# A change to a kernel

A Trainium2 kernel in raw Bass. Each change is traced through the code before it is run; then its result is given, and at the end why.

## The inputs

From the reference program:

~~~python
D_MODEL = 1024
BATCH = 1
SEQ = 512
DEPTH = 2
DEC_BATCH = 8
DEC_SEQ = 16
PAST_LEN = 1024
CHUNK = 64
A_HEADS = 16
A_HEAD_DIM = 64
A_WIDTH = A_HEADS * A_HEAD_DIM
A_DECAY_RANK = 64
A_ICLR_RANK = 64
A_GATE_RANK = 128
A_COLS = 3 * A_WIDTH + A_DECAY_RANK + A_ICLR_RANK + A_GATE_RANK
A_GN_EPS = 64e-5
B_HEADS = 4
B_KEY_DIM = 256
B_VAL_DIM = 512
B_QK_WIDTH = B_HEADS * B_KEY_DIM
B_V_WIDTH = B_HEADS * B_VAL_DIM
B_COLS = 2 * B_QK_WIDTH + 2 * B_V_WIDTH
GATE_COLS = 2 * D_MODEL
IN_COLS = A_COLS + B_COLS + GATE_COLS
FFN_HIDDEN = 4 * D_MODEL
ROPE_BASE = 10000.0
NORM_EPS = 1e-6
kernel_name = 'hybrid_rwkv7_retention_streaming_encoder_step'
_drawn_inputs = setup_inputs
def setup_inputs(seed: int = 0) -> dict:
    key = jax.random.key(seed)
    ks = jax.random.split(key, 32)
    f32 = jnp.float32
    def nrm(i, shape, scale):
        return jax.random.normal(ks[i], shape, f32) * scale
    return {
        'x_prompt': nrm(0, (BATCH, SEQ, D_MODEL), 1.0),
        'x_sample': nrm(1, (DEC_BATCH, DEC_SEQ, D_MODEL), 1.0),
        'state_shift': nrm(2, (DEPTH, DEC_BATCH, A_COLS), 1.0),
        'state_rwkv': nrm(3, (DEPTH, DEC_BATCH, A_HEADS, A_HEAD_DIM, A_HEAD_DIM), 0.3),
        'state_ret': nrm(4, (DEPTH, DEC_BATCH, B_HEADS, B_KEY_DIM, B_VAL_DIM), 0.3),
        'c_prompt': nrm(5, (BATCH, D_MODEL), 1.0),
        'c_sample': nrm(6, (DEC_BATCH, D_MODEL), 1.0),
        'ada_w': nrm(7, (DEPTH, D_MODEL, 6 * D_MODEL), 0.5 * D_MODEL ** -0.5),
        'ada_b': nrm(8, (DEPTH, 6 * D_MODEL), 0.02),
        'norm_pre': 1.0 + nrm(9, (DEPTH, 2, D_MODEL), 0.02),
        'norm_post': 1.0 + nrm(10, (DEPTH, 2, D_MODEL), 0.02),
        'w_in': nrm(11, (DEPTH, D_MODEL, IN_COLS), D_MODEL ** -0.5),
        'a_mu': jax.random.uniform(ks[12], (DEPTH, A_COLS), f32, 0.0, 1.0),
        'a_w0': jax.random.uniform(ks[13], (DEPTH, A_WIDTH), f32, -6.0, -1.0),
        'a_w2': nrm(14, (DEPTH, A_DECAY_RANK, A_WIDTH), 0.1),
        'a_a0': nrm(15, (DEPTH, A_WIDTH), 0.1),
        'a_a2': nrm(16, (DEPTH, A_ICLR_RANK, A_WIDTH), 0.5 * A_ICLR_RANK ** -0.5),
        'a_g2': nrm(17, (DEPTH, A_GATE_RANK, A_WIDTH), A_GATE_RANK ** -0.5),
        'a_kk': 0.85 + nrm(18, (DEPTH, A_WIDTH), 0.05),
        'a_ka': 1.0 + nrm(19, (DEPTH, A_WIDTH), 0.05),
        'a_rk': nrm(20, (DEPTH, A_HEADS, A_HEAD_DIM), 0.1),
        'a_ln_w': 1.0 + nrm(21, (DEPTH, A_WIDTH), 0.02),
        'a_ln_b': nrm(22, (DEPTH, A_WIDTH), 0.02),
        'w_branch_a': nrm(23, (DEPTH, A_WIDTH, D_MODEL), A_WIDTH ** -0.5),
        'w_branch_b': nrm(24, (DEPTH, B_V_WIDTH, D_MODEL), B_V_WIDTH ** -0.5),
        'w_out': nrm(25, (DEPTH, D_MODEL, D_MODEL), D_MODEL ** -0.5),
        'w_ffn_up': nrm(26, (DEPTH, D_MODEL, FFN_HIDDEN), D_MODEL ** -0.5),
        'w_ffn_down': nrm(27, (DEPTH, FFN_HIDDEN, D_MODEL), FFN_HIDDEN ** -0.5),
    }
def setup_inputs(seed=0):
    import zlib
    import numpy as np
    out = dict(_drawn_inputs(seed))
    spreads = {}
    factors = {'norm_post': 4.794, 'a_ln_w': 8.0, 'a_ln_b': 8.0}
    for name, (base, spread) in spreads.items():
        noise = np.random.default_rng([zlib.crc32(name.encode()), seed]).standard_normal(out[name].shape)
        drawn = base * np.exp(spread * noise) if base else spread * noise
        out[name] = __import__('jax').numpy.asarray(drawn.astype(out[name].dtype))
    for name, factor in factors.items():
        out[name] = (out[name] * factor).astype(out[name].dtype)
    return out
~~~

## The kernel

This version passes the check below. Parts that the changes do not touch are left out, as marked.

~~~python
import numpy as np
import concourse.bass as bass
from concourse import mybir
from contextlib import ExitStack
F32 = mybir.dt.float32
F32R = mybir.dt.float32r
ACT = mybir.ActivationFunctionType
ALU = mybir.AluOpType
D = 1024
DEPTH = 2
SEQ, DEC_B, DEC_T, PAST = 512, 8, 16, 1024
TOK = SEQ + DEC_B * DEC_T
HALF = TOK // 2
NBLK = TOK // 128
PB = SEQ // 128
KD = D // 128
A_COLS, B_COLS = 3328, 6144
A_T = A_COLS // 128
# ... lines 19 to 21 left out
LEVELS = 7
S_LEVELS = 4
EPS, GN_EPS = 1e-6, 64e-5
NSTREAM = 1 + DEC_B
SCR = 20508
# ... lines 27 to 52 left out
    for lv in range(LEVELS):
# ... lines 54 to 104 left out
def jobs_of_layer():
# ... lines 106 to 112 left out
    jobs.append(("gate0", 8, 8, "a"))
    for h in range(RH):
        jobs.append((f"g{h}", 2, 8, "a"))
        jobs.append((f"bb{h}", 8, 4, "v"))
    jobs.append(("out", 8, 8, "v"))
    for f in range(8):
        jobs.append((f"up{f}", 4, 8, "a"))
# ... lines 120 to 129 left out
def rw_groups(lv):
    return (0, 1, 2) if lv < S_LEVELS else (0, 1)
RET_PE = ["tr"] + [f"s{b}" for b in range(NBLK)] + ["sp"] + [f"ss{b}" for b in range(DEC_B)] + ["rn"]
RET_VE = ["rope", "ks"] + [f"p{b}" for b in range(NBLK)] + ["qx"] + [f"ss{b}" for b in range(DEC_B)] + ["var", "y", "split"]
RET_AC = [f"v{b}" for b in range(NBLK)] + ["k", "sp", "y", "ysq", "sd", "hi"]
def rw_pe():
    out = ["wi", "ss", "bs"] + [f"t{b}" for b in range(NBLK)] + [f"s{j}" for j in range(2 * NBLK)] + ["z"]
# ... lines 137 to 143 stand in the diff
    return out + ["spo", "su", "y", "snew", "sout", "gn1", "gate", "gn2"]
def rw_ve():
    out = ["mix", "sq", "rk", "bo", "ea", "abkr"] + [f"s{j}" for j in range(2 * NBLK)] + ["lti", "x0.0", "x0.1", "x0.2"]
    for lv in range(1, LEVELS):
        out += [f"T{lv}.{g}" for g in rw_groups(lv)]
    for c in range(PB):
        out += [f"ss{c}"] * (c > 0) + [f"u{c}", f"new{c}"]
    return out + ["wm", "smask", "su", "snew", "yc", "var", "y", "split"]
# ... lines 152 to 159 stand in the diff
    out = []
    for j in range(5):
        out += [f"hx{tag}.{j}"] * (j < 4) + [f"h{tag}.{j - 1}"] * (j > 0)
    return out
def count_marks(head, rw, ba, ret, tail):
    out = []
    for l in range(DEPTH):
        out += [(l, n) for n in head(l)]
        for p in range(PAIRS):
            out += [(l, "rw", p, n) for n in rw]
        for h in range(RH):
            out += [(l, "rt", h, n) for n in ret]
        out += [(l, n) for n in tail(l)]
# ... lines 173 to 179 stand in the diff
                       lambda l: ["mg0", "mg1", "ms0", "mg2", "ms1", "mg3", "ms2", "ms3", "varm"] + four("xm") + ["x1", "var1"] + pre_marks("1") + ["varf"] + four("xf") + ["x2"])
def marks_ac():
    return count_marks(lambda l: ["silu", "par", "ct"] + [f"x{b}" for b in range(NBLK)] * (l == 0) + ["mod"] + four("sq0") + ["sd0"] + four("hi0") + ["lora"],
                       rw_ac(), 0, RET_AC,
                       lambda l: ["mh0", "mh1", "mh2", "mh3", "nsh"] + four("sqm") + ["sdm"] + four("sq1") + ["sd1"] + four("hi1") + four("sqf") + ["sdf"] + [f"o{b}" for b in range(NBLK)] * (l == DEPTH - 1))
def build(nc, io, outs, scratch):
    START, FREED_BY, KT = number_jobs()
    TILES = len(FREED_BY)
    PEV, VEV, ACV = marks_pe(), marks_ve(), marks_ac()
    def freed(g, by):
        return FREED_BY[:g].count(by)
    with ExitStack() as ctx:
        def sb(name, cols, dt=F32):
            return ctx.enter_context(nc.sbuf_tensor(name, [128, cols], dt))
        def sem(name):
            return ctx.enter_context(nc.semaphore(name))
        h_hi, h_lo = sb("h_hi", KD * TOK, F32R), sb("h_lo", KD * TOK, F32R)
# ... lines 197 to 199 left out
        par = sb("par", 162)
        mod = sb("mod", 48 * NSTREAM)
        mulp = sb("mulp", 4 * 8 * NSTREAM)
        nsh = sb("nsh", A_T * NSTREAM)
        psh = sb("psh", A_T * DEC_B)
        lw = sb("lw", 2 * D)
        acc = sb("acc", KD * TOK)
        scr = sb("scr", SCR)
        ps = ctx.enter_context(nc.psum_tensor("ps", [128, 8, 512], F32))
# ... lines 209 to 215 left out
        MOD = mod[:].rearrange("p (t s) -> p t s", s=NSTREAM)
        MUL = mulp[:].rearrange("p (w t s) -> p w t s", w=4, s=NSTREAM)
        NSH = nsh[:].rearrange("p (t s) -> p t s", s=NSTREAM)
        PSH = psh[:].rearrange("p (t s) -> p t s", s=DEC_B)
        P_ADA, P_PRE, P_POST, P_MU = 0, 48, 64, 80
        P_W0, P_A0, P_KK, P_KA, P_RK, P_LW, P_LB = (106 + 8 * i for i in range(7))
        def cut(at, cols, n=None):
            v = scr[:, at:at + cols]
            return (v.rearrange("p (t n) -> p t n", n=n) if n else v), at + cols
        X, at = cut(0, KD * TOK, TOK)
        S1, at = cut(at, KD * TOK, TOK)
        AW, _ = cut(at, 2 * 4096)
        XR, at2 = cut(at, NBLK * D, D)
# ... lines 229 to 236 stand in the diff
        RKVZ, at = cut(at, 3 * TOK, TOK)
        r_b, k_b, v_b = RKVZ[:, 0], RKVZ[:, 1], RKVZ[:, 2]
        ic, at = cut(at, TOK)
# ... lines 240 to 245 left out
        RM, _ = cut(at - 2 * TOK, 1024, 128)
        x_at = at
        ATR, at = cut(at, NBLK * 512, 512)
        XM, _ = cut(x_at, 2 * NBLK * 128, 128)
        XTM, _ = cut(x_at + 2 * NBLK * 128, 2 * NBLK * 128, 128)
        BKM, _ = cut(x_at, 2048, 128)
        lt_at = at
        LTI, at = cut(at, 2 * NBLK * 128, 128)
        TNS, _ = cut(lt_at, 1024, 128)
        WM, _ = cut(lt_at, 1024, 128)
        ak_at = at
        AKT, at = cut(at, 2 * NBLK * 128, 128)
        STS, _ = cut(ak_at, 1024, 128)
# ... lines 259 to 261 left out
        S, at = cut(at, 128)
# ... lines 263 to 270 left out
        ZT, _ = cut(SCR - 2 * TOK, 2 * TOK, TOK)
        Z_, U0, WT, U = (b.rearrange("p (t n) -> p t n", n=128) for b in (k_b, ic, kk, v_b))
        yb = cu
        T1 = AKT
        QKV, at = cut(0, 8 * TOK, TOK)
        Y4 = QKV[:, 4:8]
        VG, _ = cut(4 * TOK, 8 * TOK, TOK)
# ... lines 278 to 286 left out
        assert at <= SCR - 2 * TOK, at
        RT1, _ = cut(12 * TOK, 2 * TOK, TOK)
        KS = lw[:].rearrange("p (b k n) -> p b k n", b=DEC_B, n=128)
# ... lines 290 to 296 stand in the diff
        pe_mark, ve_mark, ac_mark = sem("pe_mark"), sem("ve_mark"), sem("ac_mark")
        ve_order, ac_order = sem("ve_order"), sem("ac_order")
        w_in = [sem("w_in0"), sem("w_in1")]
        hi_done, lo_done, mm_done = sem("hi_done"), sem("lo_done"), sem("mm_done")
        psum_read_a, psum_read_v = sem("psum_read_a"), sem("psum_read_v")
        tmp_used, relu_done, sq_done, up_sq = sem("tmp_used"), sem("relu_done"), sem("sq_done"), sem("up_sq")
        const_in, par_in, ada_in, x_in, ret_in, rw_in, lw_in, m_in, x_back = (
            sem("const_in"), sem("par_in"), [sem("ada_in0"), sem("ada_in1")], sem("x_in"), sem("ret_in"), sem("rw_in"),
# ... lines 305 to 310 stand in the diff
            sem("x_out"), sem("m_out"), sem("rw_out"), sem("sh_out"), sem("y_out"), sem("kp_out"))
        zero_done = sem("zero_done")
        def halves(a):
# ... lines 314 to 316 left out
        w_in_v = io["w_in"].rearrange("l (k p) (c n) -> l c p k n", p=128, n=128)
        up_v = io["w_ffn_up"].rearrange("l (k p) (c n) -> l c p k n", p=128, n=128)
        down_v = io["w_ffn_down"].rearrange("l (f k p) (c n) -> l f c p k n", p=128, k=4, n=128)
        ba_v = io["w_branch_a"].rearrange("l (f k p) (c n) -> l f c p k n", p=128, k=4, n=128)
        bb_v = io["w_branch_b"].rearrange("l (f k p) (c n) -> l f c p k n", p=128, k=4, n=128)
        out_v = io["w_out"].rearrange("l (k p) (c n) -> l c p k n", p=128, n=128)
        ada_v = io["ada_w"].rearrange("l (k p) (c n) -> l c p k n", p=128, n=512)
        def weight_of(l, name, i):
# ... lines 325 to 328 left out
            if name == "gate0":
# ... lines 330 to 342 left out
        def job_tiles(eng, l, name, tile, peel=0):
            g0 = START[l, name]
# ... lines 345 to 363 left out
        def wait_mark(eng, which, *key):
            s_, v_ = {"pe": (pe_mark, PEV), "ve": (ve_mark, VEV), "ac": (ac_mark, ACV)}[which]
            eng.wait_ge(s_, v_[key])
        @block.sync
        def _(sp):
            def load_tile(l, name):
                kt = dict((j[0], j[2]) for j in jobs_of_layer())[name]
                def tile(g, i, s):
                    if isinstance(g, int) and g - 4 in spilled:
                        f, place = spilled[g - 4]
                        sp.wait_ge(psum_read_a, freed(g - 3, "a"))
                        sp.dma_start(scratch["z"][place], ZT[:, f % 2]).then_inc(z_out[f % 2], 16)
                    if not isinstance(g, int) or g >= 2:
                        sp.wait_ge(lo_done, g - 1)
                    sp.dma_start(WR[:, s, 0:kt], weight_of(l, name, i)).then_inc(w_in[s], 16)
                job_tiles(sp, l, name, tile, 4 if name[0] == "b" else 2)
            spilled = {}
            for l in range(DEPTH):
                for p in range(PAIRS):
                    for i, (g, place, _) in enumerate(filler(l, p)):
                        spilled[g] = (spill_number(l, p, i), place)
                for h in range(RH):
# ... lines 386 to 394 stand in the diff
                        sp.wait_ge(ada_used, m - 1)
                    sp.dma_start(AW[:, 4096 * (n % 2):4096 * (n % 2) + 4096].rearrange("p (k n) -> p k n", k=8), ada_v[l, n]
                                 ).then_inc(ada_in[n % 2], 16)
                for name, *_ in jobs_of_layer()[1:]:
                    load_tile(l, name)
        @block.gpsimd
# ... lines 401 to 409 stand in the diff
                    src = io[nm][l]
# ... lines 411 to 425 stand in the diff
                wait_mark(po, "ve", l, "h0.3")
                po.wait_ge(x_out, 16 * (l + 1))
                po.memset(SN, 0.0).then_inc(zero_done, 1)
                po.wait_ge(zero_done, l + 1)
                for p in range(PAIRS):
# ... lines 431 to 438 left out
                    for q in range(2):
                        sl = slice(64 * q, 64 * q + 64)
                        po.dma_start(SN[sl, :, sl], io["state_rwkv"][l, :, 2 * p + q].rearrange("b v k -> v b k")).then_inc(rw_in, 16)
# ... lines 442 to 448 left out
                po.dma_start(C2[:, 0:2 * TOK], io["const2"][:, 0:2 * TOK]).then_inc(ret_in, 16)
                def queries_and_keys(h):
# ... lines 451 to 454 left out
                    for a, src, n in HEAD_CONSTS:
                        po.dma_start(C2[:, 2 * TOK + a:2 * TOK + a + n], io["const2"][:, src + n * h:src + n * (h + 1)]).then_inc(ret_in, 16)
                queries_and_keys(0)
                for h in range(RH):
# ... lines 459 to 461 left out
                    if h == 0:
                        po.wait_ge(tmp_used, 40 * l + 8)
                        po.dma_start(scratch["m"], ACC).then_inc(m_out, 16)
                    for b in range(DEC_B + 1):
                        n = 8 * (RH * l + h) + b
                        if b < DEC_B:
                            if n >= 3:
                                po.wait_ge(sr_out[n % 3], 16 * (n // 3))
                            po.dma_start(SR[:, n % 3].rearrange("p (k v) -> p k v", k=2),
                                         io["state_ret"][l, b, h].rearrange("(k p) v -> p k v", p=128)).then_inc(sr_in[n % 3], 16)
# ... lines 472 to 475 left out
                    wait_mark(po, "ac", l, "rt", h, "sp")
# ... lines 477 to 487 left out
                for t in range(KD):
                    po.wait_ge(psum_read_v, freed(START[l, f"bb{RH - 1}"] + t, "v"))
                    po.dma_start(MS[:, t], scratch["m"][:, t]).then_inc(m_in, 16)
                    po.dma_start(G1[:, t], scratch["z"][SPILLED - 8 + t]).then_inc(m_in, 16)
                wait_mark(po, "ve", l, "mg3")
                po.dma_start(X, scratch["x"]).then_inc(x_back, 16)
                wait_mark(po, "ac", l, "nsh")
                po.dma_start(outs[2][l], NSR[0:1, :]).then_inc(sh_out, 16)
                po.dma_start(outs[5][l], NSR[1:NSTREAM, :]).then_inc(sh_out, 16)
            for b in range(NBLK):
                wait_mark(po, "ac", DEPTH - 1, f"o{b}")
                dst = outs[0][0, 128 * b:128 * b + 128] if b < PB else outs[1].rearrange("b t n -> (b t) n")
                po.dma_start(dst, XR[:, b]).then_inc(y_out, 16)
            po.wait_ge(y_out, 16 * NBLK)
            po.wait_ge(sh_out, 32 * DEPTH)
        @block.tensor
        def _(pe):
            mark_n = [0]
            def mark(ins, *key):
                mark_n[0] += 1
                assert PEV[key] == mark_n[0], (key, mark_n)
                ins.then_inc(pe_mark, 1)
            def mm(out, lhsT, rhs, start=True, stop=True):
                return pe.matmul(out, lhsT, rhs, start=start, stop=stop, skip_group_check=True)
# ... lines 512 to 525 stand in the diff
                            last = mm(ps[:, 2 * s + hf, 0:HALF], w[:, s, k], x[:, k, HALF * hf:HALF * hf + HALF],
                                      start=(k == 0 and n_ == 0), stop=(k == kt - 1 and n_ == 2))
                    return last
                if parts:
                    pe.wait_ge(lo_done, g0 + 2)
                    for j, part in enumerate(parts):
                        wait_mark(pe, "ve", *part)
                        for t in range(2):
                            for k in (2 * j, 2 * j + 1):
                                last = step((g0 + t) % 2, k)
                            if j == len(parts) - 1:
                                last.then_inc(mm_done, 1)
                def tile(g, i, s):
                    if parts and isinstance(i, int) and i < 2:
                        return
# ... lines 541 to 554 stand in the diff
                        last = mm(ps[:, bank + hf, 0:HALF], mat, src[:, i, HALF * hf:HALF * hf + HALF], i == 0, i == n - 1)
                return last
            def rwkv(l, p):
                W = lambda e, n: wait_mark(pe, e, l, "rw", p, n)
                M = lambda ins, n: mark(ins, l, "rw", p, n)
                tiles_ = filler(l, p)
                def quarter(i, q):
                    g = tiles_[i][0]
                    if q == 0:
                        pe.wait_ge(lo_done, g + 1)
                        psum_clear(g)
                    for k in (2 * q, 2 * q + 1):
                        for n_, (w, x) in enumerate(((WH, H[0]), (WH, H[1]), (WL, H[0]))):
                            for hf in range(2):
                                last = mm(ps[:, hf, 0:HALF], w[:, g % 2, k], x[:, k, HALF * hf:HALF * hf + HALF],
# ... lines 570 to 573 left out
                if p % 4 == 0:
                    psum_clear(START[l, f"z{p}"])
# ... lines 576 to 578 left out
                for hf in range(2):
                    mm(ps[:, 2 + hf, 0:HALF], lw[0:64, ch], ZL[0:64, 0, HALF * hf:HALF * hf + HALF])
# ... lines 581 to 601 left out
                for j in range(2 * NBLK):
# ... lines 603 to 607 left out
                    M(mm(ps[:, (2, 3, 6, 7)[j % 4], :], w[:, 128 * b:128 * b + 128], ATR[:, b]), f"s{j}")
# ... lines 609 to 613 left out
                for m in range(2 * NBLK):
                    last = mm(flat(5, 128 * m, 128), AKT[:, m], TOKB[:, 4 * (m // 2) + 3])
# ... lines 616 to 618 left out
                for g in range(3):
                    for m in range(4 * g, min(4 * g + 4, 2 * NBLK)):
                        last = tr(ps[:, 2 + g, 128 * (m % 4):128 * (m % 4) + 128], LTI[:, m])
                    M(last, f"lt{g}")
                W("ac", "z")
                tb, xb_ = (2, 3, 4), (5, 6, 7)
                for lv in range(1, LEVELS):
                    for g in rw_groups(lv):
                        if lv == 1:
                            W("ve", f"x0.{g}")
                        else:
                            W("ac", f"XT{lv - 1}.{g}")
                        for m in range(4 * g, min(4 * g + 4, 2 * NBLK)):
                            last = mm(ps[:, tb[g], 128 * (m % 4):128 * (m % 4) + 128], LTI[:, m], XM[:, m])
                        M(last, f"T{lv}.{g}")
# ... lines 634 to 642 stand in the diff
                    point(f"lb{lv}")
                W("ac", f"XT{S_LEVELS - 1}.2")
                for g in (0, 1):
                    W("ac", f"XT{LEVELS - 1}.{g}")
                for m in range(2 * NBLK):
                    b, q = m // 2, m % 2
                    mm(flat(2, 128 * m, 128), XTM[:, m], Z_[:, b])
                    last = mm(flat(5, 128 * b, 128)[64 * q:64 * q + 64], TOKB[:, 4 * b, 64 * q:64 * q + 64], XTM[:, m])
# ... lines 651 to 654 left out
                for b in range(DEC_B):
                    last = tr(flat(2, 128 * b, 128), SN[:, b])
                M(last, "sT")
                def own_terms(bank, c0, b, first):
                    for q in range(2):
                        sl, o = slice(64 * q, 64 * q + 64), ps[64 * q:64 * q + 64, bank, c0:c0 + 128]
                        mm(o, U[:, b, sl], BRT[:, 2 * b + q], first, False)
                        last = mm(o, TOKB[:, 4 * b + 3, sl], KRT[:, 2 * b + q], False, True)
                    return last
                for c in range(PB):
                    t = slice(128 * c, 128 * c + 128)
                    if c:
                        W("ve", f"ss{c}")
                        M(mm(ps[:, 4, 0:128], WT[:, c], SS), f"u{c}")
# ... lines 669 to 708 left out
            def retention(l, h):
# ... lines 710 to 740 left out
                for v in range(4):
                    mm(ps[:, 4, 128 * v:128 * v + 128], VT[:, PB, 128 * v:128 * v + 128], PT[:, 1280:1408], v == 0, False)
                W("ve", "ks")
                W("ve", "qx")
                W("ac", "sp")
                for b in range(DEC_B):
                    n = 8 * (RH * l + h) + b
                    pe.wait_ge(sr_in[n % 3], 16 * (n // 3 + 1))
                    for v in range(4):
                        for k in range(2):
                            c = 512 * k + 128 * v
                            mm(ps[:, 4, 128 * v:128 * v + 128], SR[:, n % 3, c:c + 128], QX[:, k, b], False, b == DEC_B - 1 and k == 1)
                    if b:
                        W("ve", f"ss{b - 1}")
                    for k in range(2):
                        last = mm(ps[:, 5 + k, :], KS[:, b, k], VT[:, PB])
# ... lines 757 to 760 left out
            def norm_sums(l, name, wait, src):
                for j in range(4):
                    wait_mark(pe, "ac", l, f"{wait}.{j}")
                    for i in (2 * j, 2 * j + 1):
                        for hf in range(2):
                            last = mm(ps[:, hf, 0:HALF], ones, src[:, i, HALF * hf:HALF * hf + HALF], i == 0, i == KD - 1)
# ... lines 767 to 779 stand in the diff
                    last = tr(ps[:, 2, NSTREAM * k:NSTREAM * k + NSTREAM], CR[0:NSTREAM, 128 * k:128 * k + 128])
                mark(last, l, "ct")
                if l == 0:
                    pe.wait_ge(x_in, 32)
                    wait_mark(pe, "ac", l, "par")
                    wait_mark(pe, "ac", l, "ct")
                    for b in range(NBLK):
                        if b == 4:
                            wait_mark(pe, "ac", l, "x0")
                        for k in range(KD):
                            last = tr(ps[:, 2 * (b % 4) + k // 4, 128 * (k % 4):128 * (k % 4) + 128], XR[:, b, 128 * k:128 * k + 128])
                        mark(last, l, f"x{b}")
                    wait_mark(pe, "ac", l, "x4")
                wait_mark(pe, "ac", l, "par")
                wait_mark(pe, "ac", l, "ct")
                for n in range(13):
                    m = 12 * l + n
                    if n < 12:
# ... lines 798 to 801 left out
                        for k in range(KD):
                            last = mm(ps[0:NSTREAM, 5 + n % 2, :], CT[:, k], a[:, k], k == 0, k == KD - 1)
                        last.then_inc(ada_used, 1)
                    if n:
                        pe.wait_ge(ada_row, m)
                        for j in range(4):
# ... lines 808 to 813 stand in the diff
                wait_mark(pe, "ac", l, "lora")
                pe.wait_ge(lw_in, 48 * (l + 1))
                for p in range(PAIRS):
# ... lines 817 to 820 left out
                gemm(l, "gate0")
                for h in range(RH):
# ... lines 823 to 825 left out
                    gemm(l, f"bb{h}")
                gemm(l, "out", [(l, f"ms{j}") for j in range(4)])
                psum_clear(START[l, "up0"])
                for t in range(A_T):
                    last = tr(ps[0:NSTREAM, t // 4, 128 * (t % 4):128 * (t % 4) + 128], NSH[:, t])
                mark(last, l, "nsh")
                wait_mark(pe, "ac", l, "nsh")
                norm_sums(l, "mix", "sqm", ACC)
                wait_mark(pe, "ve", l, "varm")
# ... lines 835 to 841 stand in the diff
            wait_mark(pe, "ve", DEPTH - 1, "x2")
            for b in range(NBLK):
                if b == 4:
                    wait_mark(pe, "ac", DEPTH - 1, "o0")
                for k in range(KD):
                    last = tr(ps[:, 2 * (b % 4) + k // 4, 128 * (k % 4):128 * (k % 4) + 128], X[:, k, 128 * b:128 * b + 128])
                mark(last, DEPTH - 1, f"o{b}")
        @block.scalar
        def _(ac):
            mark_n, order_n = [0], [0]
            def do(out, in_, f=ACT.Copy, **kw):
                order_n[0] += 1
                ac.activation(out, in_, f, **kw).then_inc(ac_order, 1)
                ac.wait_ge(ac_order, order_n[0])
            def mark(*key):
                mark_n[0] += 1
                assert ACV[key] == mark_n[0], (key, mark_n)
                ac.sem_inc(ac_mark, 1)
            def split(g, s, kt):
                ac.wait_ge(w_in[s], (g - s) * 8 + 16)
                if not isinstance(g, int) or g >= 2:
                    ac.wait_ge(mm_done, g - 1)
                ac.activation(WH[:, s, 0:kt], WR[:, s, 0:kt], ACT.Copy).then_inc(hi_done, 1)
            def gemm(l, name):
                g0, n, kt = START[l, name], *next((j[1], j[2]) for j in jobs_of_layer() if j[0] == name)
                t0 = 40 * l + (8 + 4 * int(name[2:]) if name[:2] == "up" else 0)
                def tile(g, i, s):
                    par_ = i % 2 if isinstance(i, int) else (s - g0) % 2
                    if FREED_BY[g0] == "a":
                        ac.wait_ge(mm_done, g + 1)
                        src = two_banks(2 * s)
                        if name == "lora":
                            ac.activation(halves(ZL[:, i]), src, ACT.Copy).then_inc(psum_read_a, 1)
                        elif name.startswith("rkv"):
                            ac.activation(halves(RKVZ[:, i]), src, ACT.Copy).then_inc(psum_read_a, 1)
                        elif name == "gate0":
                            if not isinstance(i, int) or i >= 2:
                                ac.wait_ge(tmp_used, i + (t0 - 1))
                            ac.activation(halves(ZT[:, par_]), src, ACT.Sigmoid).then_inc(psum_read_a, 1)
                        else:
                            ac.wait_ge(tmp_used, i + (t0 - 1))
                            ac.activation(halves(TM[:, par_]), src, ACT.Relu).then_inc(psum_read_a, 1)
                            ac.wait_ge(psum_read_a, freed(g, "a") + 1)
                            ac.activation(R[0][:, i], TM[:, par_], ACT.Square).then_inc(up_sq, 1)
                job_tail(l, name, tile)
            def job_tail(l, name, tile):
                g0 = START[l, name]
# ... lines 889 to 899 left out
            def job_tiles_ve(eng, l, name, tile):
                g0 = START[l, name]
# ... lines 902 to 934 left out
            def rwkv(l, p):
# ... lines 936 to 939 left out
                def beside(i, q):
                    if q == 3:
                        g, _, gate = tiles_[i]
# ... lines 943 to 946 left out
                        ac.activation(halves(ZT[:, f % 2]), two_banks(0), ACT.Silu if gate else ACT.Copy).then_inc(psum_read_a, 1)
# ... lines 948 to 979 left out
                point("lti")
                for lv in range(1, LEVELS):
# ... lines 982 to 990 stand in the diff
                    point(f"lb{lv}")
                W("pe", "uw")
# ... lines 993 to 1032 left out
            def retention(l, h):
                W = lambda e, n: wait_mark(ac, e, l, "rt", h, n)
                M = lambda n: mark(l, "rt", h, n)
                def gate(i):
                    g, f = START[l, f"g{h}"] + i, gate_number(l, h, i)
                    ac.wait_ge(z_out[f % 2], 16 * (f // 2))
                    if h == 0:
                        ac.wait_ge(tmp_used, 40 * l + 8)
                    ac.wait_ge(mm_done, g + 1)
                    ac.activation(halves(ZT[:, f % 2]), two_banks(2 * (g % 2)), ACT.Sigmoid).then_inc(psum_read_a, 1)
# ... lines 1043 to 1051 left out
                W("pe", "sp")
# ... lines 1053 to 1055 left out
                M("sp")
# ... lines 1057 to 1067 left out
                do(R[0], Y4)
                M("hi")
                gate(1)
# ... lines 1071 to 1082 stand in the diff
                mark(l, "ct")
                if l == 0:
                    for b in range(NBLK):
                        wait_mark(ac, "pe", l, f"x{b}")
                        do(X[:, :, 128 * b:128 * b + 128], ps[:, 2 * (b % 4):2 * (b % 4) + 2, :].rearrange("p a (t n) -> p (a t) n", n=128))
                        mark(l, f"x{b}")
                for n in range(12):
# ... lines 1090 to 1092 left out
                        ac.wait_ge(ada_turned, m - 1)
                    do(CR[0:NSTREAM, 512 * (n % 2):512 * (n % 2) + 512], ps[0:NSTREAM, 5 + n % 2, :])
                    ac.sem_inc(ada_row, 1)
# ... lines 1096 to 1101 stand in the diff
                wait_mark(ac, "ve", l, "h0.3")
                gemm(l, "lora")
                wait_mark(ac, "ve", l, "lora")
                do(ZL[0:64, 0], ZL[0:64, 0], ACT.Tanh)
                do(ZL[:, 1], ZL[:, 1], ACT.Sigmoid)
                mark(l, "lora")
                gemm(l, "rkv0")
# ... lines 1109 to 1115 left out
                gemm(l, "gate0")
                for h in range(RH):
                    retention(l, h)
                    gemm(l, f"bb{h}")
                for j in range(4):
                    wait_mark(ac, "ve", l, f"mg{j}")
                    do(H[0][:, 2 * j:2 * j + 2], ACC[:, 2 * j:2 * j + 2])
                    mark(l, f"mh{j}")
                gemm(l, "out")
                wait_mark(ac, "pe", l, "nsh")
                do(NSR[0:NSTREAM, :], ps[0:NSTREAM].rearrange("p a n -> p (a n)")[:, 0:A_COLS])
                mark(l, "nsh")
                ac.wait_ge(psum_read_v, freed(START[l, "up0"], "v"))
                norm(l, S1, ACC, "m")
                norm(l, X, S1, "1", lambda j: wait_mark(ac, "ve", l, f"xm.{j}"))
# ... lines 1131 to 1135 left out
                ac.wait_ge(psum_read_v, freed(START[l, "down7"] + 8, "v"))
                norm(l, S1, ACC, "f")
            wait_mark(ac, "ve", DEPTH - 1, "x2")
            ac.wait_ge(sh_out, 32 * DEPTH)
# ... lines 1140 to 1144 left out
        def _(ve):
# ... lines 1146 to 1154 left out
            def mark(*key):
                mark_n[0] += 1
                assert VEV[key] == mark_n[0], (key, mark_n)
                ve.sem_inc(ve_mark, 1)
# ... lines 1159 to 1168 left out
            def gemm(l, name, beside=None):
                g0 = START[l, name]
                n, kt = next((j[1], j[2]) for j in jobs_of_layer() if j[0] == name)
                up0 = 32 * l + (4 * int(name[2:]) if name[:2] == "up" else 0)
                ga0 = freed(g0, "a")
                if name == "gate0":
                    ve.wait_ge(psum_read_v, freed(g0, "v"))
                def tile(g, i, s):
                    par_ = i % 2 if isinstance(i, int) else (s - g0) % 2
                    src = two_banks(2 * s)
                    if name[:2] in ("ba", "bb", "ou", "do"):
                        ve.wait_ge(mm_done, g + 1)
                        dst = halves((ACC if name[0] == "b" else S1)[:, i])
                        if name[-1] == "0" or name == "out":
                            ve.tensor_copy(dst, src).then_inc(psum_read_v, 1)
                        else:
                            ve.wait_ge(psum_read_v, i + (freed(g0, "v") - 7))
                            ve.tensor_tensor(dst, src, dst, ADD).then_inc(psum_read_v, 1)
                    elif name == "gate0":
                        ve.wait_ge(psum_read_a, i + (ga0 + 1))
                        ve.tensor_tensor(ACC[:, i], ACC[:, i], ZT[:, par_], MUL_).then_inc(tmp_used, 1)
                    elif name[:2] == "up":
                        ve.wait_ge(psum_read_a, i + (ga0 + 1))
                        ve.tensor_tensor(FT[:, par_], TM[:, par_], TM[:, par_], MUL_).then_inc(sq_done, 1)
                        ve.wait_ge(sq_done, i + (32 * l + 4 * int(name[2:]) + 1))
                        ve.wait_ge(up_sq, i + (up0 + 1))
                        ve.tensor_tensor(R[1][:, i], FT[:, par_], R[0][:, i].bitcast(F32), SUB).then_inc(tmp_used, 1)
# ... lines 1196 to 1254 left out
            def rwkv(l, p):
# ... lines 1256 to 1266 left out
                else:
                    ve.wait_ge(psum_read_a, freed(START[l, "rkv0"] + 3, "a"))
# ... lines 1269 to 1404 left out
            def rope(l, h):
# ... lines 1406 to 1409 left out
                for j in (0, 2):
                    x1, x2 = QKV[:, j], QKV[:, j + 1]
# ... lines 1412 to 1464 left out
            for l in range(DEPTH):
                wait_mark(ve, "ac", l, "mod")
# ... lines 1467 to 1475 left out
                ve.wait_ge(psum_read_a, freed(START[l, "rkv0"], "a"))
# ... lines 1477 to 1499 left out
                ve.wait_ge(m_in, 32 * KD * (l + 1))
                ve.wait_ge(psum_read_v, freed(START[l, "out"], "v"))
# ... lines 1502 to 1526 left out
def program(nc, shapes):
    io = {n: nc.dram_tensor(f"in_{n}_dram", s, F32, kind="ExternalInput").ap() for n, s in shapes.items()}
# ... lines 1529 to 1541 left out
~~~

## The check

Each version is built for the chip and then run in the instruction-level simulator with its race detector on. The run must end, and the outputs must be finite and agree with the reference within bounds. A version can fail by a data race, a semaphore race, a deadlock, NaN or inf, wrong values, a read of memory that it has not written, or a refusal by the build. The simulator fills memory that was never written with NaN and refuses most reads of bytes that still belong to an earlier tile.

## Change 1, to the kernel above

~~~diff
--- before.py
+++ after.py
@@ -137,7 +137,7 @@
     out += [f"lt{g}" for g in range(3)]
     for lv in range(1, LEVELS):
         out += [f"T{lv}.{g}" for g in rw_groups(lv)]
-        out += [f"{w}{lv}.{g}" for g in rw_groups(lv) for w in ("X", "XT")]
+        out += x_marks(lv)
     out += ["uw", "sT"]
     for c in range(PB):
         out += [f"u{c}"] * (c > 0) + [f"new{c}"]
@@ -152,8 +152,12 @@
 def rw_ac():
     out = ["sig", "nr", "ea", "exp"] + [f"t{b}" for b in range(NBLK)] + ["z"]
     for lv in range(1, LEVELS):
-        out += [f"{w}{lv}.{g}" for g in rw_groups(lv) for w in ("X", "XT")]
+        out += x_marks(lv)
     return out + ["uw", "sT", "spo", "y", "sout", "gate", "sd", "hi"]
+def last_level(lv, g):
+    return lv == (S_LEVELS if g == 2 else LEVELS) - 1
+def x_marks(lv):
+    return [f"{w}{lv}.{g}" for g in rw_groups(lv) for w in ("X", "XT")[last_level(lv, g):]]
 def four(name):
     return [f"{name}.{j}" for j in range(4)]
 def pre_marks(tag):
@@ -173,7 +177,7 @@
     assert len(set(out)) == len(out)
     return {k: n + 1 for n, k in enumerate(out)}
 def marks_pe():
-    return count_marks(lambda l: ["par", "ct"] + [f"x{b}" for b in range(NBLK)] * (l == 0) + ["n0"], rw_pe(), 0, RET_PE,
+    return count_marks(lambda l: ["par", "ct"] + [f"x{b}" for b in range(NBLK)] * (l == 0) + ["shr", "n0"], rw_pe(), 0, RET_PE,
                        lambda l: ["nsh", "mix", "n1", "ffn"] + [f"o{b}" for b in range(NBLK)] * (l == DEPTH - 1))
 def marks_ve():
     return count_marks(lambda l: ["mod", "var0"] + pre_marks("0") + ["lora"], rw_ve(), 0, RET_VE,
@@ -229,8 +233,7 @@
         TM, at3 = cut(at, 2 * TOK, TOK)
         FT, at3 = cut(at3, 2 * TOK, TOK)
         RS, at3 = cut(at3, TOK)
-        at4 = 2 * KD * TOK + 8192
-        PR, at4 = cut(at4, 256)
+        PR, at4 = cut(at3, 256)
         CR, at4 = cut(at4, D)
         CT, at4 = cut(at4, 8 * NSTREAM, NSTREAM)
         ZL, at = cut(0, 2 * TOK, TOK)
@@ -290,7 +293,7 @@
         HEAD_CONSTS = ((0, K_MW, SEQ), (512, K_MS, 128), (640, K_QD, DEC_T), (656, K_KP, PB), (660, K_KS, DEC_B))
         H_MW, H_MS, H_QD, H_KP, H_KS = (C2[:, 2 * TOK + a:2 * TOK + a + n] for a, _, n in HEAD_CONSTS)
         cosT, sinT = C2[:, 0:TOK], C2[:, TOK:2 * TOK]
-        NSR, _ = cut(2 * KD * TOK + 3200, A_COLS)
+        NSR, _ = cut(2 * KD * TOK, A_COLS)
         SHR, _ = cut(KD * TOK, A_COLS)
         MS, _ = cut(2 * KD * TOK, KD * TOK, TOK)
         G1, _ = cut(KD * TOK, KD * TOK, TOK)
@@ -305,6 +308,7 @@
             sem("lw_in"), sem("m_in"), sem("x_back"))
         sr_in = [sem(f"sr_in{i}") for i in range(3)]
         sr_out = [sem(f"sr_out{i}") for i in range(3)]
+        shr_in = sem("shr_in")
         ada_used, ada_row, ada_turned = sem("ada_used"), sem("ada_row"), sem("ada_turned")
         z_out, z_in, qk_in, vg_in = [sem("z_out0"), sem("z_out1")], sem("z_in"), sem("qk_in"), sem("vg_in")
         x_out, m_out, rw_out, sh_out, y_out, kp_out = (
@@ -386,9 +390,15 @@
                     for i in range(2):
                         spilled[START[l, f"g{h}"] + i] = (gate_number(l, h, i), SPILLED - 8 + 2 * h + i)
             sp.dma_start(c1[:], io["const1"]).then_inc(const_in, 16)
+            sp.dma_start(XR[:, 0:PB], io["x_prompt"][0].rearrange("(b p) n -> p b n", p=128)).then_inc(x_in, 16)
+            sp.dma_start(XR[:, PB], io["x_sample"].rearrange("b t n -> (b t) n")).then_inc(x_in, 16)
             for l in range(DEPTH):
                 load_tile(l, "lora")
-                wait_mark(sp, "pe", l, "x4" if l == 0 else "ct")
+                if l:
+                    wait_mark(sp, "ve", l - 1, "x2")
+                    sp.wait_ge(sh_out, 32 * l)
+                else:
+                    wait_mark(sp, "pe", l, "x4")
                 for n in range(12):
                     m = 12 * l + n
                     if m >= 2:
@@ -401,9 +411,9 @@
         def _(po):
             for l in range(DEPTH):
                 if l:
-                    wait_mark(po, "ve", l - 1, "x2")
-                    wait_mark(po, "pe", l - 1, "ffn")
-                    po.wait_ge(sh_out, 32 * l)
+                    wait_mark(po, "ve", l - 1, "mg3")
+                po.dma_start(CR[0:1, :], io["c_prompt"]).then_inc(par_in, 16)
+                po.dma_start(CR[1:NSTREAM, :], io["c_sample"]).then_inc(par_in, 16)
                 rows = [(0, "ada_b", 0), (48, "norm_pre", 0), (64, "norm_post", 0), (80, "a_mu", 0)]
                 rows += [(8 * j, nm, 128) for j, nm in enumerate(["a_w0", "a_a0", "a_kk", "a_ka", "a_rk", "a_ln_w", "a_ln_b"])]
                 for r0, nm, col in rows:
@@ -411,15 +421,13 @@
                     src = src.rearrange("a b -> (a b)") if len(src.shape) == 2 else src
                     n = src.shape[0] // 128
                     po.dma_start(PR[r0:r0 + n, col:col + 128], src.rearrange("(t n) -> t n", n=128)).then_inc(par_in, 16)
-                po.dma_start(CR[0:1, :], io["c_prompt"]).then_inc(par_in, 16)
-                po.dma_start(CR[1:NSTREAM, :], io["c_sample"]).then_inc(par_in, 16)
-                po.dma_start(SHR[0:DEC_B, :], io["state_shift"][l]).then_inc(par_in, 16)
-                if l == 0:
-                    po.dma_start(XR[:, 0:PB], io["x_prompt"][0].rearrange("(b p) n -> p b n", p=128)).then_inc(x_in, 16)
-                    po.dma_start(XR[:, PB], io["x_sample"].rearrange("b t n -> (b t) n")).then_inc(x_in, 16)
                 po.dma_start(lw[0:64, 0:D], io["a_w2"][l]).then_inc(lw_in, 16)
                 po.dma_start(lw[64:128, 0:D], io["a_a2"][l]).then_inc(lw_in, 16)
                 po.dma_start(lw[:, D:2 * D], io["a_g2"][l]).then_inc(lw_in, 16)
+                if l:
+                    wait_mark(po, "ve", l - 1, "x2")
+                    wait_mark(po, "pe", l - 1, "ffn")
+                po.dma_start(SHR[0:DEC_B, :], io["state_shift"][l]).then_inc(shr_in, 16)
                 if l == 0:
                     wait_mark(po, "ac", 0, "x4")
                 po.dma_start(scratch["x"], X).then_inc(x_out, 16)
@@ -512,14 +520,18 @@
             def tr(out, in_):
                 n = in_.shape[0]
                 return pe.transpose(out, in_, c1[0:n, C_ID:C_ID + n])
+            def psum_clear(g):
+                pe.wait_ge(psum_read_a, freed(g, "a"))
+                if freed(g, "v"):
+                    pe.wait_ge(psum_read_v, freed(g, "v"))
             def gemm(l, name, parts=()):
                 g0 = START[l, name]
                 kt = dict((j[0], j[2]) for j in jobs_of_layer())[name]
                 by = FREED_BY[g0]
                 hi, lo = R if kt == 4 else H
-                pe.wait_ge(psum_read_a, freed(g0, "a"))
-                if freed(g0, "v"):
-                    pe.wait_ge(psum_read_v, freed(g0, "v"))
+                behind = name in ("rkv0", "gate0", "out") or name[:2] in ("bb", "do") or (name[:2] == "up" and name != "up0")
+                if not behind or parts:
+                    psum_clear(g0)
                 def step(s, k):
                     for n_, (w, x) in enumerate(((WH, hi), (WH, lo), (WL, hi))):
                         for hf in range(2):
@@ -541,14 +553,14 @@
                     pe.wait_ge(lo_done, g + 1)
                     if not isinstance(i, int) or i >= 2:
                         pe.wait_ge(psum_read_a if by == "a" else psum_read_v, i + (freed(g0, by) - 1))
+                    elif behind:
+                        psum_clear(g - 1)
                     for k in range(kt):
+                        if name[:2] == "do" and isinstance(i, int) and i == 0:
+                            pe.wait_ge(tmp_used, 40 * l + 8 + 4 * int(name[-1]) + k + 1)
                         last = step(s, k)
                     last.then_inc(mm_done, 1)
                 job_tiles(pe, l, name, tile, 2)
-            def psum_clear(g):
-                pe.wait_ge(psum_read_a, freed(g, "a"))
-                if freed(g, "v"):
-                    pe.wait_ge(psum_read_v, freed(g, "v"))
             def channel_sums(mat, src, n, bank):
                 for hf in range(2):
                     for i in range(n):
@@ -634,9 +646,10 @@
                     point(f"la{lv}")
                     for g in rw_groups(lv):
                         W("ve", f"T{lv}.{g}")
-                        for m in range(4 * g, min(4 * g + 4, 2 * NBLK)):
-                            last = mm(ps[:, xb_[g], 128 * (m % 4):128 * (m % 4) + 128], XTM[:, m], T1[:, m])
-                        M(last, f"X{lv}.{g}")
+                        if not last_level(lv, g):
+                            for m in range(4 * g, min(4 * g + 4, 2 * NBLK)):
+                                last = mm(ps[:, xb_[g], 128 * (m % 4):128 * (m % 4) + 128], XTM[:, m], T1[:, m])
+                            M(last, f"X{lv}.{g}")
                         for m in range(4 * g, min(4 * g + 4, 2 * NBLK)):
                             last = mm(ps[:, tb[g], 128 * (m % 4):128 * (m % 4) + 128], T1[:, m], XTM[:, m])
                         M(last, f"XT{lv}.{g}")
@@ -767,13 +780,11 @@
                 mark(last, l, name)
             pe.wait_ge(const_in, 16)
             for l in range(DEPTH):
-                pe.wait_ge(par_in, 14 * 16 * (l + 1))
+                pe.wait_ge(par_in, 13 * 16 * (l + 1))
                 if l:
                     wait_mark(pe, "ve", l - 1, "varf")
                 tr(ps[:, 0, 0:106], PR[0:106, 0:128])
-                tr(ps[:, 0, 106:162], PR[0:56, 128:256])
-                for t in range(A_T):
-                    last = tr(ps[:, 1, 8 * t:8 * t + 8], SHR[0:DEC_B, 128 * t:128 * t + 128])
+                last = tr(ps[:, 0, 106:162], PR[0:56, 128:256])
                 mark(last, l, "par")
                 wait_mark(pe, "ac", l, "silu")
                 for k in range(KD):
@@ -808,6 +819,11 @@
                             t = 4 * (n - 1) + j
                             last = tr(ps[:, 7, NSTREAM * t:NSTREAM * t + NSTREAM], CR[0:NSTREAM, 512 * ((n - 1) % 2) + 128 * j:512 * ((n - 1) % 2) + 128 * j + 128])
                         last.then_inc(ada_turned, 1)
+                pe.wait_ge(shr_in, 16 * (l + 1))
+                for t in range(A_T):
+                    last = tr(ps[:, 2, 8 * t:8 * t + 8], SHR[0:DEC_B, 128 * t:128 * t + 128])
+                mark(last, l, "shr")
+                wait_mark(pe, "ac", l, "mod")
                 norm_sums(l, "n0", "sq0", S1)
                 gemm(l, "lora", [(l, f"h0.{j}") for j in range(4)])
                 gemm(l, "rkv0")
@@ -835,7 +851,6 @@
                 norm_sums(l, "n1", "sq1", S1)
                 for f in range(8):
                     gemm(l, f"up{f}", [(l, f"h1.{j}") for j in range(4)] if f == 0 else ())
-                    pe.wait_ge(tmp_used, 40 * l + 8 + 4 * (f + 1))
                     gemm(l, f"down{f}")
                 psum_clear(START[l, "down7"] + 8)
                 norm_sums(l, "ffn", "sqf", ACC)
@@ -982,9 +997,10 @@
                     point(f"la{lv}")
                     for g in rw_groups(lv):
                         n = 2 if g == 2 else 4
-                        W("pe", f"X{lv}.{g}")
-                        do(XM[:, 4 * g:4 * g + n], ps[:, 5 + g, 0:128 * n].rearrange("p (t n) -> p t n", n=128))
-                        M(f"X{lv}.{g}")
+                        if not last_level(lv, g):
+                            W("pe", f"X{lv}.{g}")
+                            do(XM[:, 4 * g:4 * g + n], ps[:, 5 + g, 0:128 * n].rearrange("p (t n) -> p t n", n=128))
+                            M(f"X{lv}.{g}")
                         W("pe", f"XT{lv}.{g}")
                         do(XTM[:, 4 * g:4 * g + n], ps[:, 2 + g, 0:128 * n].rearrange("p (t n) -> p t n", n=128))
                         M(f"XT{lv}.{g}")
@@ -1071,12 +1087,11 @@
             split(0, 0, 8)
             split(1, 1, 8)
             for l in range(DEPTH):
-                ac.wait_ge(par_in, 14 * 16 * (l + 1))
+                ac.wait_ge(par_in, 13 * 16 * (l + 1))
                 do(CR[0:NSTREAM, :], CR[0:NSTREAM, :], ACT.Silu)
                 mark(l, "silu")
                 wait_mark(ac, "pe", l, "par")
                 do(par[:], ps[:, 0, 0:162])
-                do(psh[:], ps[:, 1, 0:208])
                 mark(l, "par")
                 wait_mark(ac, "pe", l, "ct")
                 do(CT, ps[:, 2, 0:72].rearrange("p (k s) -> p k s", s=NSTREAM))
@@ -1096,6 +1111,8 @@
                 ac.wait_ge(ada_turned, 12 * (l + 1))
                 do(mod[:], ps[:, 7, 0:432])
                 mark(l, "mod")
+                wait_mark(ac, "pe", l, "shr")
+                do(psh[:], ps[:, 2, 0:208])
                 norm(l, X, S1, "0")
                 high_part(l, "0", START[l, "lora"])
                 ac.wait_ge(x_out, 16 * (l + 1))
~~~

### Trace

1. Hunks in order.
 - `rw_pe`, `rw_ac`: mark lists use `x_marks(lv)`, dropping `X` marks at each group's last level.
 - `marks_pe`: new mark `shr` before `n0`.
 - Layout: `PR`, `CR`, `CT` move in `scr`, from column 18432 to `at3`.
 - `NSR` moves from 10240+3200 to 10240.
 - New semaphore `shr_in`.
 - `sync`: loads `XR` at the start; layer 1's `AW` loads wait on `x2` and `sh_out`.
 - `gpsimd`: parameter loads wait only on `mg3` for l=1; `SHR` goes to `shr_in`; the `XR` loads leave this queue.
 - `tensor`: `psum_clear` hoisted; `behind` jobs defer it; `down` waits on `tmp_used` per k; last `X` matmuls removed; `SHR` transposes move to bank 2.
 - `scalar`: `par_in` count is 13; last `X` copies removed; `psh` copied after `mod`.

2. Mark lists. `last_level(lv, g)` is lv == 3 for g=2 and lv == 6 for g=0,1. `("X","XT")[True:]` is `("XT",)`. At lv=1 all six names remain. At lv=3 the list is X3.0, XT3.0, X3.1, XT3.1, XT3.2. At lv=6 it is XT6.0, XT6.1. The PE loop skips `M(last, f"X{lv}.{g}")` under the same test, and the scalar loop skips its wait, copy and mark likewise. Does anything later read the missing result? The next `T` multiplies `LTI[:, m], XM[:, m]`, and no next level exists for that group; the final matmuls read `XTM`. Counts agree, so this closes.

3. `par_in`. `rows` has 4 + 7 = 11 entries, plus two `CR` loads, giving 13 DMAs of 16. The waits read `13 * 16 * (l + 1)`: 208, then 416. `SHR` now counts on `shr_in`, 16 per layer, and PE waits `16 * (l + 1)`. The counts agree.

4. The layout with numbers. TOK = 512 + 128 = 640, KD*TOK = 5120.
 - `X` is 0..5120, `S1` is 5120..10240, so `at` = 10240.
 - `AW, _ = cut(at, 2 * 4096)` is 10240..18432 and leaves `at` at 10240.
 - `XR, at2 = cut(at, NBLK * D, D)` is 10240..15360; its end goes to `at2`, not `at`.
 - `TM` is 10240..11520, `FT` 11520..12800, `RS` 12800..13440, so `at3` = 13440.
 - New `PR` is 13440..13696, `CR` 13696..14720, `CT` 14720..14792.
 - The old start was 2*5120 + 8192 = 18432, exactly the end of `AW` and past `XR`. The new start is inside both.

5. Question: are the overlapped writes separated in time? `XR[:, 3]` is 13312..14336 and `XR[:, 4]` is 14336..15360. `CR` covers 13696..14720, in blocks 3 and 4. At kernel start `sync` issues
 `sp.dma_start(XR[:, 0:PB], io["x_prompt"]...).then_inc(x_in, 16)` and
 `sp.dma_start(XR[:, PB], io["x_sample"]...).then_inc(x_in, 16)`
 with no wait before them. `gpsimd` at l=0 skips `if l:` and issues
 `po.dma_start(CR[0:1, :], io["c_prompt"]).then_inc(par_in, 16)` and
 `po.dma_start(CR[1:NSTREAM, :], io["c_sample"])`,
 also with no wait. Both write partitions 0..8, columns 13696..14720. The `XR` writes cover all 128 partitions. One queue is SP, the other Pool, and nothing between them is a semaphore. The Trainium skill's DMA page says that nothing orders DMAs across the engines and that the ordering available is the completion semaphore. These are therefore two unordered writes to the same SBUF bytes, on the first instructions of the kernel. The `PR` rows, 106 partitions at columns 13440..13696, collide with `XR[:, 3]` in the same way.

6. Could an order arise from the readers? PE waits `par_in` before transposing `PR` and waits `x_in` only later, for the x transposes. Neither wait stands before the second writer. So the overlap stays open.

7. Further along, the same layout meets `AW`. For n=0 the `AW` DMA writes 10240..14336 and for n=1 14336..18432. `CT` at 14720..14792 is the stationary operand of every `mm(ps[0:NSTREAM, 5 + n % 2, :], CT[:, k], a[:, k], ...)` for n in 0..11. The n=1 load overwrites `CT` after `x4`, with only `m >= 2` waiting on `ada_used`. So the n=0 matmuls race with it too and later ones would read weights in place of the conditioning. `CR` is likewise rewritten by scalar in columns 13696..14720, on top of `AW` halves being loaded.

8. Layer 1 prefetch. `NSR` is now 10240..13568, so it covers `PR`'s first 128 columns, 13440..13568. After `mg3` `gpsimd` reloads `PR` rows 0..105 while scalar's `do(NSR[0:NSTREAM, :], ...)` waits only on the PE mark `nsh`. `gpsimd` waits for `ac nsh` and issues the `sh_out` stores before that reload, but does not wait for `sh_out` between. The stores read `NSR` rows 0..8 while the `PR` load writes columns 13440..13568 of those rows: a second unordered pair.

9. Deferred clears. For a `behind` job at i=0, `psum_clear(g - 1)` asks for the reads up to g-1, hence the drain of tile g-2, whose banks 2*s are reused. At i=1 it asks for those before g0, again tile g-2. That covers the slot being written. `down` waits `40*l + 8 + 4*f + k + 1` for k = 0..3, matching one `tmp_used` per `up` tile after the 8 gate ones. This closes for the banks printed.

10. `SHR` in bank 2. The earlier `CT` transposes to bank 2 are read by scalar before `ct`, and for l=0 the x blocks' bank 2 reads precede `x4`, which PE awaits. `shr` is followed by scalar's copy of `psh` before `norm` writes `S1` over `SHR`. No fault shows there. The `behind` form and the sync waits show no cycle in the printed lines.

11. Weighing: step 5's pair is met first, on every schedule, at kernel start, since no wait precedes either DMA. The overwritten `CT` of step 7 would give wrong values later, but it is itself also an unordered access and comes after. The forecast is a data race on `scr` columns 13440..14720 between the `XR` loads and the `CR`/`PR` loads.

Verdict before the run: it fails with a data race (chance of passing: 2 in 100).

### Result

The version failed with a data race.

~~~text
RaceCondition: Single-core race (core 0)
WRITE(scr) without proper synchronization with prior op WRITE(scr) that updates par_in to 16, but this WRITE only waited on par_in >= 0. Both are SDMA packets (numbered per (queue, engine) ring, over the whole run, in the order their producers registered them): prior is packets on SWDGE queue 0 (qPoolDynamic) engines 0,1,2,3,4,5,6,7,8,9,10,11,12,13,14,15 (#0 on engine 0); current is packets on HWDGE queue of SP (qSPDynamicHW) engines 0,1,2,3,4,5,6,7,8,9,10,11,12,13,14,15 (#1 on engine 0): different DMA queues, and nothing but a waited semaphore orders packets across queues. Remedy: wait the ea [cut]
Prior Instruction I-2020 :  PL DMACopy out=[dt.float32@scr_set+13696:[[20508, 1], [64, 16], [1, 64]]] in=[dt.float32@in_c_prompt_dram_set:[[64, 16], [1, 1], [1, 64]]] queue=qPoolDynamic mode=Copy oob_is_err=True cce_op=AluOpType.bypass single_packet=False ant_dge_precooked=False  update:S[par_in]+=16
Current Instruction I-53 :  SP DMACopy out=[dt.float32@scr_set+10240:[[20508, 128], [1024, 4], [1, 1024]]] in=[dt.float32@in_x_prompt_dram_set:[[1024, 128], [131072, 4], [1, 1024]]] queue=qSPDynamicHW mode=Copy oob_is_err=True cce_op=AluOpType.bypass single_packet=False ant_dge_precooked=True  update:S[x_in]+=16
~~~

## Trying a fix

Step 5 found it: `par_in` belongs to the `CR` load at 13696, `x_in` to `XR` at 10240; the remedy text is cut. Base 18432 clears `XR` and `AW`; no early wait saves `CT`. `NSR` returns to 13440, because its stores also race `TM`, `FT` and `RS` writes.

~~~diff
--- before.py
+++ after.py
@@ -234,5 +234,5 @@
         FT, at3 = cut(at3, 2 * TOK, TOK)
         RS, at3 = cut(at3, TOK)
-        PR, at4 = cut(at3, 256)
+        PR, at4 = cut(2 * KD * TOK + 8192, 256)
         CR, at4 = cut(at4, D)
         CT, at4 = cut(at4, 8 * NSTREAM, NSTREAM)
@@ -294,5 +294,5 @@
         H_MW, H_MS, H_QD, H_KP, H_KS = (C2[:, 2 * TOK + a:2 * TOK + a + n] for a, _, n in HEAD_CONSTS)
         cosT, sinT = C2[:, 0:TOK], C2[:, TOK:2 * TOK]
-        NSR, _ = cut(2 * KD * TOK, A_COLS)
+        NSR, _ = cut(2 * KD * TOK + 3200, A_COLS)
         SHR, _ = cut(KD * TOK, A_COLS)
         MS, _ = cut(2 * KD * TOK, KD * TOK, TOK)
~~~

`PR`, `CR` and `CT` take 18432..19784, past `AW`; `NSR` takes 13440..16768, past `RS` and before `PR`. The early loads stay. In layer 1 they now meet `ZT` (from 19228) and whatever retention kept there; `mg3` follows the `G1` loads, so those uses are likely over, though the left-out waits decide it. The deferred clears and the `psh` move never ran and may hide a second fault. A pass is likely. Chance of passing: 77 in 100.

The patched version passed the check.

The pass confirms the base of 18432, which cures the reported fault: the `XR` and parameter loads now write disjoint bytes. The early loads stay; only the new addresses are given up. The `NSR` hunk had no run of its own, and "its stores also race" is likely rather than shown: it rests on left-out lines, as does the forecast's reading of `ZT`. The patched version was not run on a chip.

## Why change 1 failed

The Trainium skill's DMA page gives the rule: nothing orders DMAs across the engines, so two writes to the same bytes need a wait on the first one's completion semaphore, or separate bytes. Before the change the bytes were separate: `at4 = 2 * KD * TOK + 8192` put `PR` past the end of `XR`, at the end of `AW`.

A chip can be harmed: whichever write of the reported pair lands last overwrites bytes of the other, and conditioning rows or `x_prompt` rows that have not been read yet are lost (not run).

The trace in hindsight. The forecast was right, and step 5 decided it. One detail in step 5 is false: "The `PR` rows, 106 partitions at columns 13440..13696". The 106 rows fill 13440..13568; columns 13568..13696 take only 56 rows. The collision with `XR[:, 3]` stands.

Step 7's loss of `CT` under `AW` and step 8's `sh_out` reads against the `PR` reload were not reached by the failing run. The patched version has neither: `PR`, `CR` and `CT` together fill 18432..19784, and `NSR` is 13440..16768. Step 8 set the moved `NSR` only against `PR`; its overlap with `TM`, `FT` and `RS` went unnamed in the trace. The pass leaves steps 9 and 10 without a simulator complaint.

To carry over. When a change moves buffers inside a shared scratch, or moves their loads, add up each buffer's column range. Where two ranges overlap on the same partitions and at least one access is a write, check what orders the two accesses. For two DMA writes a wait on the first one's completion semaphore does that; a shared queue alone does not.
